# A change to a kernel

A Trainium2 kernel in Tile. Each change is traced through the code before it is run; then its result is given, and at the end why.

## The inputs

From the reference program:

~~~python
D_MODEL = 1024
BATCH = 1
SEQ = 256
DEPTH = 2
HEAD_DIM = 64
FOX_HEADS = 8
FOX_WIDTH = FOX_HEADS * HEAD_DIM
DIFF_HEADS = 4
DIFF_QK_WIDTH = DIFF_HEADS * 2 * HEAD_DIM
DIFF_V_DIM = 2 * HEAD_DIM
DIFF_V_WIDTH = DIFF_HEADS * DIFF_V_DIM
IN_SPLIT_SIZES = (FOX_WIDTH, FOX_WIDTH, FOX_WIDTH, FOX_HEADS, DIFF_QK_WIDTH, DIFF_QK_WIDTH, DIFF_V_WIDTH, D_MODEL, D_MODEL)
IN_SPLIT_POINTS = tuple(int(p) for p in np.cumsum(IN_SPLIT_SIZES)[:-1])
N_IN = int(sum(IN_SPLIT_SIZES))
FOX_V_OFFSET = 2 * FOX_WIDTH
DIFF_V_OFFSET = 3 * FOX_WIDTH + FOX_HEADS + 2 * DIFF_QK_WIDTH
BLOCK_Q = 128
REL_BUCKETS = 32
REL_MAX_DISTANCE = 128
FGATE_BIAS_INIT = 3.0
D_FF = 2816
N_EXPERTS = 8
TOP_K = 2
D_FF_EXPERT = 3584
LN_EPS = 1e-5
SUBLN_EPS = 1e-5
DEEPNORM_ALPHA = (2.0 * DEPTH) ** 0.25
DEEPNORM_BETA = (8.0 * DEPTH) ** -0.25
N_DENSE = (DEPTH + 1) // 2
N_MOE = DEPTH // 2
kernel_name = 'hybrid_fox_diffattn_deepnorm_moe'
~~~

The reference program's inputs, by name, type and shape:

~~~text
x: float32 [1, 256, 1024]
ln_in_g: float32 [1024]
ln_in_b: float32 [1024]
w_in: float32 [2, 1024, 5128]
b_fgate: float32 [2, 8]
lam_q1: float32 [2, 64]
lam_k1: float32 [2, 64]
lam_q2: float32 [2, 64]
lam_k2: float32 [2, 64]
subln_g: float32 [2, 128]
w_branch_fox: float32 [2, 512, 1024]
w_branch_diff: float32 [2, 512, 1024]
w_out: float32 [2, 1024, 1024]
ln_mix_g: float32 [2, 1024]
ln_mix_b: float32 [2, 1024]
rel_bias: float32 [32, 4]
w_ffn_gate_up: float32 [1, 1024, 5632]
w_ffn_down: float32 [1, 2816, 1024]
w_router: float32 [1, 1024, 8]
w_expert_gate_up: float32 [1, 8, 1024, 7168]
w_expert_down: float32 [1, 8, 3584, 1024]
ln_ffn_g: float32 [2, 1024]
ln_ffn_b: float32 [2, 1024]
~~~

## The kernel

This version passes the check below. Parts that the changes do not touch are left out, as marked.

~~~python
import math
from contextlib import ExitStack
import numpy as np
import concourse.bass as bass
from concourse import mybir
F32 = mybir.dt.float32
F32R = mybir.dt.float32r
BF = mybir.dt.bfloat16
I32 = mybir.dt.int32
AF = mybir.ActivationFunctionType
OP = mybir.AluOpType
AX = mybir.AxisListType.X
D = 1024
S = 256
DEPTH = 2
KT = D // 128
FOX = 512
D_FF = 2816
FK = D_FF // 128
NE = 8
FE = 3584
ALPHA = (2.0 * DEPTH) ** 0.25
EPS = 1e-5
BIG = -1e30
C_FQ, C_FK, C_FV, C_FG = 0, 512, 1024, 1536
C_DQ, C_DK, C_DV, C_GA, C_GB = 1544, 2056, 2568, 3080, 4104
PW = 2048
# ... lines 28 to 48 left out
class Body:
    def __init__(self, ctx, tc, a):
        self.tc, self.nc, self.a = tc, tc.nc, a
        self.const = ctx.enter_context(tc.tile_pool(name="const", bufs=1))
        self.wp = ctx.enter_context(tc.tile_pool(name="wp", bufs=3))
        self.keep = ctx.enter_context(tc.tile_pool(name="keep", bufs=2))
        self.dram = ctx.enter_context(tc.tile_pool(name="scr", bufs=1, space=bass.MemoryType.DRAM))
        self.nraw, self.nw = 4, 3
        self.extra, self.turn = None, 0
    def bank(self, tag, bufs):
        return self.ps.tile([128, 512], F32, name=tag, tag=tag, bufs=bufs)
    def side(self, ctx, name):
        return ctx.enter_context(self.tc.tile_pool(name=name, bufs=1, side="right", reuse_waits="tile"))
    def banks(self, ctx, name, **banks):
        self.nb = banks
        self.ps = ctx.enter_context(self.tc.tile_pool(name=name, bufs=1, space=bass.MemoryType.PSUM, reuse_waits="tile"))
    def mm_bank(self):
        return self.bank("mm", self.nb["mm"])
    def tp_bank(self):
        return self.bank("tp", self.nb["tp"])
    def aux_bank(self):
        return self.bank("aux", self.nb["aux"])
    def o_bank(self):
        return self.bank("o", self.nb["o"])
    def sm_bank(self):
        return self.bank("sm", self.nb["sm"])
    def mm(self, out, lhsT, rhs, start, stop):
        self.nc.tensor.matmul(out, lhsT, rhs, start=start, stop=stop)
    def gran(self, name, dt=F32):
        return self.wk.tile([128, 1024], dt, name=name, tag="g", bufs=self.ng)
    def hgran(self, name, dt=F32):
        return self.keep.tile([128, 1024], dt, name=name, tag="hT", bufs=4)
    def hrow(self, name, dt=F32):
        return self.keep.tile([128, D], dt, name=name, tag="h", bufs=4)
    def raw(self):
        pool, n = self.wp, self.nraw
        if self.extra:
            self.turn = (self.turn + 1) % (self.nraw + self.extra[1])
            if self.turn >= self.nraw:
                pool, n = self.extra
        return pool.tile([128, PW], F32, name="raw", tag="raw", bufs=n)
    def piece(self, src, behind=False):
        nc = self.nc
        A, B = src.shape[1], src.shape[2]
        n = A * B
        raw = self.raw()
        nc.sync.dma_start(raw[:, :n].rearrange("p (a b) -> p a b", b=B), src)
        hi = self.wp.tile([128, PW], F32R, name="whi", tag="whi", bufs=self.nw)
        lo = self.wp.tile([128, PW], F32R, name="wlo", tag="wlo", bufs=self.nw)
        with ExitStack() as ctx:
            if behind:
                for ins in self.hold:
                    ctx.enter_context(self.tc.issue_after(ins.ins))
            self.split(hi[:, :n], lo[:, :n], raw[:, :n])
        return (hi[:, :n].rearrange("p (a b) -> p a b", b=B),
                lo[:, :n].rearrange("p (a b) -> p a b", b=B))
    def tok(self, out, xT, k0, w, t, c0, c1, first, last):
        wh, wl = w
        n = wh.shape[1]
        xh, xl = xT
        for i in range(n):
            h = xh(k0 + i, t)
            self.mm(out, h, wh[:, i, c0:c1], first and i == 0, False)
            self.mm(out, h, wl[:, i, c0:c1], False, False)
            self.mm(out, xl(k0 + i, t), wh[:, i, c0:c1], False, last and i == n - 1)
    def feat(self, out, xT, k0, w, c0):
        wh, wl = w
        n = wh.shape[1]
        xh, xl = xT
        for i in range(n):
            h = xh(k0 + i, None)
            self.mm(out, wl[:, i, c0:c0 + 128], h, i == 0, False)
            self.mm(out, wh[:, i, c0:c0 + 128], h, False, False)
            self.mm(out, wh[:, i, c0:c0 + 128], xl(k0 + i, None), False, i == n - 1)
    def split(self, hi, lo, src):
        return (self.nc.scalar.activation(hi, src, AF.Copy),
                self.nc.vector.tensor_sub(lo, src, hi.bitcast(F32)))
    def wide(self, name, gran):
        t = {}
        for part in "hl":
            for half in range(2):
                t[part, half] = gran(name + part + str(half), F32R)
        def get(part):
            def f(kt, tt):
                g = t[part, kt // 4]
                c = (kt % 4) * 256
                if tt is None:
                    return g[:, c:c + 256]
                return g[:, c + tt * 128:c + tt * 128 + 128]
            return f
        return t, (get("h"), get("l"))
    def put_T(self, parts, src, tt):
        b = self.tp_bank()
        for i in range(4):
            self.nc.tensor.transpose(b[:, i * 128:(i + 1) * 128], src[:, i * 128:(i + 1) * 128], self.ident)
        cut = [p.rearrange("p (k s) -> p k s", s=256)[:, :, tt * 128:(tt + 1) * 128] for p in parts]
        return self.split(cut[0], cut[1], b.rearrange("p (k s) -> p k s", s=128))
    def rsqrt(self, v, n):
        nc = self.nc
        y, q, m = (self.keep.tile([128, 4], F32, name=f"rs_{i}", bufs=4)[:, :n] for i in "yqm")
        nc.vector.tensor_scalar(y.bitcast(I32), v.bitcast(I32), -0.5, float(0x5F3759DF), op0=OP.mult, op1=OP.add)
        nc.vector.tensor_scalar(m, v, -0.5, None, op0=OP.mult)
        for _ in range(3):
            if n == 1:
                nc.vector.scalar_tensor_tensor(q, y, m, y, op0=OP.mult, op1=OP.mult)
            else:
                nc.vector.tensor_mul(q, y, y)
                nc.vector.tensor_mul(q, q, m)
            nc.vector.scalar_tensor_tensor(y, q, 1.5, y, op0=OP.add, op1=OP.mult)
        return y
    def gb_load(self, g, b, tag):
        nc = self.nc
        out = []
        for ap in (g, b):
            halves = []
            for hf in range(2):
                x = self.wk.tile([128, 512], F32, name="ln_gb", tag=tag[0], bufs=tag[1])
                nc.sync.dma_start(x, bass.AP(tensor=ap.tensor, offset=ap.offset + hf * 512, ap=[[0, 128], [1, 512]]))
                halves.append(x)
            out.append(halves)
        return out
    def ln_tile(self):
        return self.keep.tile([128, 2, 6], F32, name="ln_st", bufs=4)
    def ln_stats(self, r, st, hf):
        self.nc.vector.bn_stats(out=st[:, hf], in_=r[:, hf * 512:(hf + 1) * 512])
    def ln_apply(self, r, st, gb, then):
        nc = self.nc
        mv = self.keep.tile([128, 2], F32, name="ln_mv")
        nc.vector.bn_aggr(out=mv, in_=st)
        ve = self.keep.tile([128, 1], F32, name="ln_ve")
        nc.vector.tensor_scalar(ve, mv[:, 1:2], EPS, None, op0=OP.add)
        rstd = self.rsqrt(ve, 1)
        for hf in range(2):
            cs = slice(hf * 512, hf * 512 + 512)
            nc.vector.scalar_tensor_tensor(r[:, cs], r[:, cs], mv[:, 0:1], gb[0][hf], op0=OP.subtract, op1=OP.mult)
            nc.vector.scalar_tensor_tensor(r[:, cs], r[:, cs], rstd, gb[1][hf], op0=OP.mult, op1=OP.add)
            last = then(hf)
        return last
    def setup(self):
        nc, a, c = self.nc, self.a, self.const
        pool = nc.gpsimd
        def pattern(name, shape, dt, base_val, cmp, fill, base, step, mult, tag=None):
            if tag:
                x = self.wk.tile([128, 512], dt, name=name, tag=tag, bufs=2)[:, :shape[1]]
            else:
                x = c.tile(shape, dt, name=name)
            pool.memset(x, base_val)
            pool.affine_select(out=x, in_=x, compare_op=cmp, fill=fill, base=base,
                               pattern=[[step, shape[1]]], channel_multiplier=mult)
            return x
# ... lines 199 to 203 left out
        self.identb = c.tile([128, 128], BF, name="identb")
        nc.vector.tensor_copy(self.identb, self.ident)
        self.fold = c.tile([128, 64], F32, name="fold")
        nc.vector.tensor_add(self.fold, self.ident[:, 0:64], self.ident[:, 64:128])
        self.antir = c.tile([128, 128], F32R, name="antir")
        nc.vector.tensor_copy(self.antir, anti)
        self.maskb = c.tile([128, 128], BF, name="maskb")
        nc.vector.tensor_copy(self.maskb, mask)
        self.belowb = c.tile([128, 128], BF, name="belowb")
        nc.vector.tensor_copy(self.belowb, below)
        self.onesb = c.tile([128, 128], BF, name="onesb")
        pool.memset(self.onesb, 1.0)
        self.iota = c.tile([128, 128], F32, name="iota")
        pool.iota(self.iota, pattern=[[1, 128]], base=0, channel_multiplier=0,
                  allow_small_or_imprecise_dtypes=True)
        self.iota2 = c.tile([128, 128], F32, name="iota2")
        pool.iota(self.iota2, pattern=[[0, 2], [1, 64]], base=0, channel_multiplier=0,
                  allow_small_or_imprecise_dtypes=True)
        self.tri8 = c.tile([128, 8, 8], F32, name="tri8")
        pool.memset(self.tri8, 1.0)
# ... lines 224 to 226 left out
        for t in range(2):
            x = c.tile([128, 128], F32, name=f"lx{t}")
            pool.memset(x, 0.0)
            self.lx.append(x)
        self.rows = c.tile([128, 30], F32, name="rows")
        nc.gpsimd.dma_start(self.rows, a["c_rows"])
    def setup_bias(self):
        nc, a, c = self.nc, self.a, self.const
        rel = self.at.tile([32, 4], F32, name="rel", bufs=1)
        nc.gpsimd.dma_start(rel, a["rel_bias"])
        hot = self.wk.tile([128, 512], F32, name="hot", tag="p", bufs=2)
        nc.gpsimd.dma_start(hot[:32, :384], a["c_band"][0:32])
        far = self.wk.tile([128, 512], F32, name="far", tag="p", bufs=2)
        nc.gpsimd.dma_start(far[:4, :384], a["c_band"][32:36])
        b = self.mm_bank()
        self.mm(b[:4, :384], rel, hot[:32, :384], True, True)
        band = self.at.tile([128, 512], F32, name="band", tag="pT", bufs=2)
        nc.vector.tensor_add(band[:4, :384], b[:4, :384], far[:4, :384])
        scr = self.dram.tile([4, 384], F32, name="scr")
        nc.gpsimd.dma_start(scr, band[:4, :384])
# ... lines 247 to 249 left out
        hi = self.at.tile([128, 4, 256], F32R, name="bias_h", bufs=1)
        lo = self.at.tile([128, 4, 256], F32R, name="bias_l", bufs=1)
        self.split(hi.rearrange("p h k -> p (h k)"), lo.rearrange("p h k -> p (h k)"), full)
        self.bias = (hi, lo)
    def mixer_small(self, l):
        nc, a = self.nc, self.a
        def bc(ap, n, name):
            x = self.at.tile([128, n], F32, name=name, bufs=1)
            nc.gpsimd.dma_start(x, bass.AP(tensor=ap.tensor, offset=ap.offset, ap=[[0, 128], [1, n]]))
            return x
# ... lines 260 to 263 left out
        s2 = self.at.tile([128, 2], F32, name="lam_s", bufs=1)
# ... lines 265 to 268 left out
        neg = self.at.tile([128, 1], F32, name="lam_n", bufs=1)
# ... lines 270 to 272 left out
    def forget(self, x):
        nc = self.nc
        def tmp(i):
            return self.at.tile([128, 2, 8], F32, name=f"fg{i}", bufs=1)
# ... lines 277 to 293 left out
        ch = self.wk.tile([128, 512], F32R, name="cum_h", tag="p2", bufs=2)[:, :256]
        cl = self.wk.tile([128, 512], F32, name="cum_l", tag="p2", bufs=2)[:, :256]
        self.split(ch, cl, cum[:, :256])
        r = self.rows
        L = self.at.tile([128, 256], F32R, name="cum_L", bufs=1)
        R = self.at.tile([128, 256], F32, name="cum_R", bufs=1)
# ... lines 300 to 304 left out
        RA = []
# ... lines 306 to 311 left out
    def softmax(self, b, n, w, tag):
        nc = self.nc
        b3 = b.rearrange("p (n w) -> p n w", w=w)
        m = self.at.tile([128, 4], F32, name="sm_m", bufs=4)
        nc.vector.tensor_reduce(m[:, :n], b3, axis=AX, op=OP.max, negate=True)
        p = self.wk.tile([128, 512], F32, name="p", tag=tag, bufs=2)
        s = self.at.tile([128, 4], F32, name="sm_s", bufs=4)
        for i in range(n):
            nc.scalar.activation(p[:, i * w:(i + 1) * w], b3[:, i], AF.Exp, bias=m[:, i:i + 1],
                                 accum_out=s[:, i:i + 1])
        return p, s
    def blocks_T(self, p):
        b = self.tp_bank()
        for i in range(4):
            self.nc.tensor.transpose(b[:, i * 128:(i + 1) * 128], p[:, i * 128:(i + 1) * 128], self.ident)
        pT = self.at.tile([128, 512], F32, name="pT", tag="pT", bufs=2)
        self.nc.scalar.activation(pT, b, AF.Copy)
        return pT
    def mixer(self, l, xT):
# ... lines 331 to 342 left out
        fg = self.at.tile([128, 2, 8], F32, name="fg", bufs=1)
        for t in range(2):
            v["f", t] = self.at.tile([128, 512], F32, name="fv", tag="v", bufs=4)
# ... lines 346 to 349 left out
        def proj(nm, c0, scale):
            qk[nm] = self.gran(nm)
            for i in range(2):
                wpc = self.piece(w[:, :, c0 + 256 * i:c0 + 256 * i + 256])
                b = self.mm_bank()
                for j in range(2):
                    self.feat(b[:, j * 256:(j + 1) * 256], xT, 0, wpc, j * 128)
                nc.scalar.activation(qk[nm][:, i * 512:(i + 1) * 512], b, AF.Copy, scale=scale)
                yield
            qk[nm] = qk[nm].rearrange("p (j s) -> p j s", s=256)
        def values():
            dps = {}
            for i in range(2):
                wpc = self.piece(w[:, 4 * i:4 * i + 4, C_DV:C_DV + 512])
                for t in range(2):
                    if i == 0:
                        dps[t] = self.mm_bank()
                    self.tok(dps[t], xT, 4 * i, wpc, t, 0, 512, i == 0, i == 1)
                yield
            for t in range(2):
                v["d", t] = self.at.tile([128, 512], F32, name="dv", tag="v", bufs=4)
                nc.scalar.activation(v["d", t], dps[t], AF.Copy)
        def beside(main, side, skip):
            for n, _ in enumerate(main):
                if n >= skip:
                    next(side, None)
            for _ in side:
                pass
        for part in (proj("fq", C_FQ, 0.125), proj("fk", C_FK, 1.0)):
            for _ in part:
                pass
        L, RA = self.forget(fg)
        yts = {}
        def y_tile():
            return self.at.tile([128, 512], F32, name="y", tag="y", bufs=2)
        def y_T(half):
            if half not in yts:
                yts[half] = [self.gran("yT", F32R) for _ in range(2)]
            return yts[half]
        def fox():
            for t in range(2):
                o = self.o_bank()
                si = self.at.tile([128, 8], F32, name="fsum", bufs=2)
# ... lines 393 to 422 left out
        def diff():
            for t in range(2):
                o = self.o_bank()
                kw = 128 * (t + 1)
                for g, n in ([(0, 4)] if t == 0 else [(0, 2), (2, 2)]):
                    pp = []
                    for c in range(2):
# ... lines 430 to 437 left out
                        r = self.at.tile([128, 4], F32, name="sm_r", bufs=4)
# ... lines 439 to 458 left out
                ss = self.at.tile([128, 4], F32, name="ss", bufs=2)
# ... lines 460 to 471 left out
        def gating(i):
            for nm, c0 in (("a", C_GA), ("b", C_GB)):
                wpc = self.piece(w[:, :, c0 + 256 * i:c0 + 256 * i + 256])
                b = self.mm_bank()
                for j in range(2):
                    self.feat(b[:, j * 256:(j + 1) * 256], xT, 0, wpc, j * 128)
                nc.scalar.activation(gate[nm, i // 2][:, (i % 2) * 512:(i % 2) * 512 + 512], b, AF.Tanh, scale=0.5)
                yield
        beside(fox(), (z for part in (proj("dk", C_DK, 1.0), proj("dq", C_DQ, 0.125), values()) for z in part), 0)
# ... lines 481 to 487 left out
        for i in range(2):
            wpc = [self.piece(wb[j][:, :, 512 * i:512 * i + 512]) for j in range(2)]
            for jp in range(2):
                parts = []
                for br in range(2):
# ... lines 493 to 495 left out
                    m = self.wk.tile([128, 512], F32, name="mrg", tag=("p", "p2")[br], bufs=2)
# ... lines 497 to 509 left out
        first = nk % 4
# ... lines 511 to 515 left out
        def load(i, hf):
            k0, n = cuts[i]
            pcs[i, hf] = self.piece(w[:, k0:k0 + n, hf * 512:hf * 512 + 512])
        def go(i, hf, t):
            if i == 0:
                ps[t, hf] = self.aux_bank() if hf else self.mm_bank()
            last = i == len(cuts) - 1
            self.tok(ps[t, hf], xT, cuts[i][0], pcs[i, hf], t, 0, 512, i == 0, last)
            if last:
                cs = slice(hf * 512, hf * 512 + 512)
                self.nc.vector.scalar_tensor_tensor(r[t][:, cs], h[t][:, cs], ALPHA, ps[t, hf], op0=OP.mult, op1=OP.add)
                self.ln_stats(r[t], st[t], hf)
        def norm(t):
            if t == 0:
                out.extend(self.wide("hT", self.hgran))
            return self.ln_apply(r[t], st[t], gb,
                                 lambda hf: self.put_T([out[0][p, hf] for p in "hl"], r[t][:, hf * 512:(hf + 1) * 512], t))
# ... lines 533 to 546 left out
    def ffn(self, xT):
# ... lines 548 to 550 left out
        for i in range(11):
# ... lines 552 to 557 left out
            if i == 0:
                pcs = [self.piece(w[:, :, c0:c0 + 256], c0 > 0) for c0 in (0, D_FF)]
                for t in range(2):
# ... lines 561 to 563 left out
                    s = self.wk.tile([128, 512], F32, name="silu", tag="p", bufs=2)
# ... lines 565 to 579 left out
            s = self.wk.tile([128, 512], F32, name="silu", tag="p", bufs=2)
# ... lines 581 to 583 left out
            self.split(hg["h", i // 2][:, cs], hg["l", i // 2][:, cs], s)
        def get(part):
            def f(kt, t):
                c = (kt % 4) * 256 + t * 128
                return hg[part, kt // 4][:, c:c + 128]
            return f
        return get("h"), get("l")
    def route(self, xT, h):
        nc, a = self.nc, self.a
        V = nc.vector
        def small(name, shape, dt=F32):
            return self.wk.tile(shape, dt, name=name, bufs=1)
# ... lines 596 to 602 left out
        sel = small("sel", [128, 16])
        selb = small("selb", [128, 16], BF)
        posm = small("posm", [128, 16])
        cnt = small("cnt", [128, 8])
        hot = [self.wk.tile([128, 9, 128], F32, name=f"hot{t}", bufs=1) for t in range(2)]
        x0 = [self.mm_bank() for _ in range(2)]
        for t in range(2):
            ts = slice(8 * t, 8 * t + 8)
            b = self.aux_bank()
            for kt in range(KT):
                cs = slice(kt * 8, kt * 8 + 8)
                xh, xl = xT[0](kt, t), xT[1](kt, t)
                self.mm(b[:8, :128], wl[:, cs], xh, kt == 0, False)
                self.mm(b[:8, :128], wh[:, cs], xh, False, False)
                self.mm(b[:8, :128], wh[:, cs], xl, False, kt == KT - 1)
            lgT = self.wk.tile([8, 128], F32, name="lgT", bufs=2)
            V.tensor_copy(lgT, b[:8, :128])
            tb = self.aux_bank()
            nc.tensor.transpose(tb[:, 0:8], lgT, self.ident[:8, :8])
            V.tensor_copy(lg[:, t], tb[:, 0:8])
            eq = self.wk.tile([128, 64], F32, name="rk_eq", bufs=2)
            gt = self.wk.tile([128, 64], F32, name="rk_gt", bufs=2)
# ... lines 625 to 630 left out
            rank = self.wk.tile([128, 8], F32, name="rank", bufs=2)
            V.tensor_reduce(rank, gt.rearrange("p (e j) -> p e j", j=8), axis=AX, op=OP.add)
            V.tensor_scalar(selb[:, ts], rank, 2.0, None, op0=OP.is_lt)
            V.tensor_scalar(sel[:, ts], rank, 2.0, None, op0=OP.is_lt)
            pb = self.aux_bank()
            self.mm(pb[:, 0:8], self.belowb, selb[:, ts], True, t == 0)
            if t == 1:
                self.mm(pb[:, 0:8], self.onesb, selb[:, 0:8], False, True)
            V.scalar_tensor_tensor(posm[:, ts], pb[:, 0:8], 1.0, sel[:, ts], op0=OP.add, op1=OP.mult)
            V.tensor_scalar(posm[:, ts], posm[:, ts], -1.0, None, op0=OP.add)
            V.tensor_scalar(hot[t][:, 0], self.iota, posm[:, 8 * t + 7:8 * t + 8], None, op0=OP.is_equal)
            for kt in range(KT):
                self.mm(x0[kt // 4][:, (kt % 4) * 128:(kt % 4) * 128 + 128], h[t][:, kt * 128:(kt + 1) * 128],
                        hot[t][:, 0], t == 0 and kt % 4 == 0, t == 1 and kt % 4 == 3)
        x = [self.hgran("x" + p, F32R) for p in "hl"]
        for q in range(2):
            self.split(x[0][:, q * 512:q * 512 + 512], x[1][:, q * 512:q * 512 + 512], x0[q])
        yield hot, [lambda kt, _, g=g: g[:, kt * 128:(kt + 1) * 128] for g in x]
        pb = self.aux_bank()
        self.mm(pb[:, 0:8], self.onesb, selb[:, 0:8], True, False)
        self.mm(pb[:, 0:8], self.onesb, selb[:, 8:16], False, True)
        V.tensor_copy(cnt, pb[:, 0:8])
        m = small("rt_m", [128, 2])
        V.tensor_reduce(m, lg, axis=AX, op=OP.max, negate=True)
        comb = small("comb", [128, 2, 8])
        for t in range(2):
            nc.scalar.activation(comb[:, t], lg[:, t], AF.Exp, bias=m[:, t:t + 1])
        V.tensor_mul(comb.rearrange("p t e -> p (t e)"), comb.rearrange("p t e -> p (t e)"), sel)
        s = small("rt_s", [128, 2])
        V.tensor_reduce(s, comb, axis=AX, op=OP.add)
        V.reciprocal(s, s)
        V.tensor_tensor(comb, comb, s[:, :, None].to_broadcast([128, 2, 8]), op=OP.mult)
        key = small("key", [128, 8])
        V.scalar_tensor_tensor(key, cnt, 8.0, self.rows[:, 14:22], op0=OP.mult, op1=OP.add)
        cmp = small("cmp", [128, 8, 8])
        V.tensor_tensor(cmp, key[:, None, :].to_broadcast([128, 8, 8]),
                        key[:, :, None].to_broadcast([128, 8, 8]), op=OP.is_gt)
        place = small("place", [128, 8])
        V.tensor_reduce(place, cmp, axis=AX, op=OP.add)
        at = small("at", [128, 8, 8])
        V.tensor_tensor(at, self.iota[:, 0:8, None].to_broadcast([128, 8, 8]),
                        place[:, None, :].to_broadcast([128, 8, 8]), op=OP.is_equal)
        def by_place(name, src):
            x = small("bp_t", [128, 8, 8])
            V.tensor_tensor(x, at, src[:, None, :].to_broadcast([128, 8, 8]), op=OP.mult)
            y = small(name, [128, 8])
            V.tensor_reduce(y, x, axis=AX, op=OP.add)
            return y
        eid = by_place("eid", self.iota[:, 0:8])
        eidi = small("eidi", [128, 8], I32)
        V.tensor_copy(eidi, eid)
        pos = [by_place(f"pos{t}", posm[:, 8 * t:8 * t + 8]) for t in range(2)]
        gates = [by_place(f"gate{t}", comb[:, t]) for t in range(2)]
        cnts = by_place("cnts", cnt)
        over = small("over", [128, 8])
        V.tensor_sub(over, cnts, self.rows[:, 22:30])
        overi = small("overi", [128, 8], I32)
        V.tensor_copy(overi, over)
        mx = small("omax", [128, 1])
        V.tensor_reduce(mx, over, axis=AX, op=OP.max)
        mxi = small("omaxi", [128, 1], I32)
        V.tensor_copy(mxi, mx)
        far = small("far", [128, 2])
        for t in range(2):
            V.tensor_scalar(far[:, t:t + 1], pos[t][:, 1:2], -128.0, None, op0=OP.add)
            for r in range(1, 5):
                V.tensor_scalar(hot[t][:, r], self.iota, pos[t][:, r:r + 1], None, op0=OP.is_equal)
            for r in range(5, 8):
                V.tensor_scalar(hot[t][:, r], self.iota2, pos[t][:, r:r + 1], None, op0=OP.is_equal)
            V.tensor_scalar(hot[t][:, 8], self.iota2, far[:, t:t + 1], None, op0=OP.is_equal)
        yield eidi, pos, gates, overi, mxi
    def gather(self, h, hot, idx, packed):
        w = 64 if packed else 128
        if packed:
            x = self.hgran("xp", F32R).rearrange("p (k s) -> p k s", s=128)
        else:
            x = [self.hgran("x" + p, F32R) for p in "hl"]
        for q in range(2):
            bk = self.aux_bank()
            for i in range(4):
                kt = 4 * q + i
                for t in range(2):
                    self.mm(bk[:, i * w:(i + 1) * w], h[t][:, kt * 128:(kt + 1) * 128], hot[t][:, idx, :w],
                            t == 0, t == 1)
            if packed:
                ks = slice(4 * q, 4 * q + 4)
                self.split(x[:, ks, 0:64], x[:, ks, 64:128], bk[:, :256].rearrange("p (k s) -> p k s", s=64))
            else:
                cs = slice(q * 512, q * 512 + 512)
                self.split(x[0][:, cs], x[1][:, cs], bk)
        if packed:
            return lambda kt: x[:, kt]
        return [lambda kt, _, g=g: g[:, kt * 128:(kt + 1) * 128] for g in x]
    def tile_mm(self, out, packed, x, k0, w, c0, first, last):
        if not packed:
            return self.tok(out, x, k0, w, 0, c0, c0 + 512, first, last)
        n = w[0].shape[1]
        for i in range(n):
            for j, part in enumerate(w):
                self.mm(out, x(k0 + i), part[:, i, c0:c0 + 512], first and i + j == 0, last and i == n - 1 and j == 1)
    def hidden(self, bks, packed, slots):
        nc = self.nc
        pool, tag, n_buf = slots
        if not packed:
            s = self.wk.tile([128, 512], F32, name="silu", tag="silu", bufs=4)
# ... lines 736 to 740 left out
            h = [pool.tile([128, 512], F32R, name="eh", tag=tag, bufs=n_buf) for _ in range(2)]
            self.split(h[0], h[1], tb)
            return h
        tb = self.tp_bank()
        for n, bk in enumerate(bks):
            s = self.wk.tile([128, 512], F32, name="rows", tag="silu", bufs=4)
            nc.scalar.activation(s, bk, AF.Copy)
            for i in range(4):
                self.mm(tb[:, 256 * n + i * 64:256 * n + (i + 1) * 64], s[:, i * 128:(i + 1) * 128], self.fold, True, True)
        s = self.wk.tile([128, 512], F32, name="silu", tag="silu", bufs=4)[:, :256]
        nc.scalar.activation(s, tb[:, :256], AF.Silu)
        nc.vector.tensor_mul(s, s, tb[:, 256:512])
        h = pool.tile([128, 512], F32R, name="eh", tag=tag, bufs=n_buf).rearrange("p (k s) -> p k s", s=128)
        self.split(h[:, :, 0:64], h[:, :, 64:128], s.rearrange("p (k s) -> p k s", s=64))
        return h
    def job(self, wg, wd, tiles, gates, place, hot, acc, banks):
        nc = self.nc
        hid = [[] for _ in tiles]
        dn = {}
        backs = []
        up_bank, dn_bank, out_bank = banks
        def up(c):
            bks = [[] for _ in tiles]
            for j, c0 in enumerate((512 * c, FE + 512 * c)):
                for i in range(2):
                    wpc = self.piece(wg(i, c0))
                    for n, (packed, x, _, _) in enumerate(tiles):
                        if i == 0:
                            bks[n].append(up_bank())
                        self.tile_mm(bks[n][-1], packed, x(), 4 * i, wpc, 0, i == 0, i == 1)
                    if i + j == 2:
                        for n, (packed, _, _, slots) in enumerate(tiles):
                            hid[n].append(self.hidden(bks[n], packed, slots))
                    yield 1
        def down(hf, i):
            wpc = self.piece(wd(hf, i))
            for n, (packed, _, _, _) in enumerate(tiles):
                hs = hid[n]
                if packed:
                    x = lambda kt: hs[kt // 4][:, kt % 4]
                else:
                    x = [lambda kt, _, p=p: hs[kt // 4][p][:, (kt % 4) * 128:(kt % 4) * 128 + 128] for p in range(2)]
                if i == 0:
                    dn[n] = dn_bank()
                self.tile_mm(dn[n], packed, x, 4 * i, wpc, 0, i == 0, i == 6)
            yield 1
        def end(hf):
            ys = []
            for n in range(len(tiles)):
                y = [self.wk.tile([128, 512], F32R, name="y", tag="y", bufs=self.ny) for _ in range(2)]
                self.split(y[0], y[1], dn[n])
                ys.append(y)
            last = 2 * len(tiles) - 1
            cs = slice(hf * 512, hf * 512 + 512)
            for t in range(2):
                bk = out_bank()
                k = 0
                for n in range(len(tiles)):
                    for part in ys[n]:
                        self.mm(bk, backs[n][:, t * 128:(t + 1) * 128], part, k == 0, k == last)
                        k += 1
                nc.vector.scalar_tensor_tensor(acc[t][:, cs], bk, gates()[t][:, place:place + 1], acc[t][:, cs],
                                               op0=OP.mult, op1=OP.add)
            yield 0
        def ups():
            for c in range(7):
                yield from up(c)
        def back():
            for n, (packed, _, idx, _) in enumerate(tiles):
                tb = self.tp_bank()
                for t in range(2):
                    nc.tensor.transpose(tb[:, t * 128:(t + 1) * 128], hot[t][:, idx], self.ident)
                x = self.wk.tile([128, 256], F32R, name="back", tag="back", bufs=3)
                nc.scalar.activation(x, tb[:, :256], AF.Copy)
                backs.append(x)
        def downs():
            for hf in range(2):
                for i in range(7):
                    yield from down(hf, i)
                    if hf == 0 and i == 2:
                        back()
                yield from end(hf)
        return ups(), downs()
    def moe(self, ctx, h, xT, g, b):
        nc, a, tc = self.nc, self.a, self.tc
        wg = a["w_expert_gate_up"][0]
        wd = a["w_expert_down"][0]
        def weights(e):
            if isinstance(e, int):
                sg, sd = wg[e], wd[e]
                sg = sg.rearrange("(k p) n -> p k n", p=128)
                sd = sd.rearrange("(k p) n -> p k n", p=128)
            else:
                sg = wg[bass.ds(e, 1)].rearrange("o (k p) n -> p (o k) n", p=128)
                sd = wd[bass.ds(e, 1)].rearrange("o (k p) n -> p (o k) n", p=128)
            return (lambda i, c0: sg[:, 4 * i:4 * i + 4, c0:c0 + 512]), (lambda hf, i: sd[:, 4 * i:4 * i + 4, hf * 512:hf * 512 + 512])
        def lazy(idx, packed, *slots):
            box = []
            def get():
                if not box:
                    box.append(self.gather(h, hot, idx, packed))
                return box[0]
            return packed, get, idx, slots
        ps1 = ExitStack()
        self.banks(ps1, "experts_ps", mm=4, tp=1, aux=3)
        one = self.mm_bank, self.aux_bank, self.mm_bank
        eh = self.wk, "eh", self.neh
        routing = self.route(xT, h)
        hot, x0 = next(routing)
        first = (False, lambda: x0, 0, eh)
        acc = []
        for t in range(2):
            y = self.hrow(f"acc{t}")
            nc.vector.tensor_scalar(y, h[t], ALPHA, None, op0=OP.mult)
            acc.append(y)
        late = {}
        up, down = self.job(*weights(NE - 1), [first], lambda: late["gates"], 0, hot, acc, one)
        for _ in range(4):
            next(up)
        eidi, pos, gates, overi, mxi = next(routing)
        late["gates"] = gates
        eid = {}
        def make(place, tiles, banks):
            eid[place] = nc.sync.value_load(eidi[0:1, place:place + 1], min_val=0, max_val=NE - 1)
            return self.job(*weights(eid[place]), tiles, lambda: gates, place, hot, acc, banks)
        def run(*steps):
            for part in steps:
                for _ in part:
                    pass
        def merge(x, y, nx, ny):
            i = j = 0
            more = [True, True]
            while any(more):
                k = 0 if more[0] and (not more[1] or i <= j) else 1
                n = next((x, y)[k], None)
                if n is None:
                    more[k] = False
                else:
                    i, j = i + (n / nx if k == 0 else 0), j + (n / ny if k == 1 else 0)
        for place in (2, 3, 4):
            run(up)
            tile = lazy(place, False, *eh)
            tile[1]()
            run(down)
            up, down = make(place, [tile], one)
        run(up)
        self.later.close()
        self.extra = None
        slots = self.side(self.later, "group")
        tiles = {1: [lazy(1, False, *eh), lazy(8, True, slots, "far", 7)]}
        for place in (5, 6, 7):
            tiles[place] = [lazy(place, True, slots, "near", 8)]
        for place in (1, 5):
            for x in tiles[place]:
                x[1]()
        run(down)
        ps1.close()
        self.banks(ctx, "group_ps", mm=4, sm=3, tp=1)
        self.aux_bank = self.sm_bank
        big = make(1, tiles[1], (self.mm_bank,) * 3)
        def small():
            for place in (5, 6, 7):
                up, down = make(place, tiles[place], (self.sm_bank,) * 3)
                yield from up
                for n, x in enumerate(down):
                    if n == 4 and place < 7:
                        tiles[place + 1][0][1]()
                    yield x
        merge((z for part in big for z in part), small(), 42, 126)
        self.overflow(h, hot, pos, gates, overi, mxi, weights, eid, acc)
        gb = self.gb_load(g, b, ("eh", self.neh))
        for t in range(2):
            st = self.ln_tile()
            for hf in range(2):
                self.ln_stats(acc[t], st, hf)
            def store(hf):
                cs = slice(hf * 512, hf * 512 + 512)
                nc.sync.dma_start(a["out"][t * 128:(t + 1) * 128, cs], acc[t][:, cs])
            self.ln_apply(acc[t], st, gb, store)
    def overflow(self, h, hots, pos, gates, overi, mxi, weights, eid, acc):
        nc, tc = self.nc, self.tc
        n = nc.values_load(mxi[0:1, 0:1], min_val=-S, max_val=S)
        with tc.If(n > 0):
            for place, base in ((0, 128), (1, 192), (2, 128), (3, 128), (5, 64), (6, 64), (7, 64)):
                more = nc.values_load(overi[0:1, place:place + 1], min_val=-S, max_val=S)
                with tc.If(more > 0):
                    self.rest(h, pos, gates, weights(NE - 1 if place == 0 else eid[place]), place, base, acc)
    def rest(self, h, pos, gates, w, place, base, acc):
        nc = self.nc
        wg, wd = w
        col = self.wk.tile([128, 2], F32, name="o_col", bufs=1)
        hot = []
        hb = self.tp_bank()
        for t in range(2):
            nc.vector.tensor_scalar(col[:, t:t + 1], pos[t][:, place:place + 1], -float(base), None, op0=OP.add)
            x = self.wk.tile([128, 512], F32, name="o_hot", tag="eh", bufs=self.neh)
            nc.vector.tensor_scalar(x[:, :128], self.iota, col[:, t:t + 1], None, op0=OP.is_equal)
            nc.tensor.transpose(hb[:, t * 128:(t + 1) * 128], x[:, :128], self.ident)
            hot.append(x)
        back = self.wk.tile([128, 256], F32, name="o_back", tag="back", bufs=3)
        nc.vector.tensor_copy(back, hb[:, :256])
        xT = self.hgran("o_xT")
        for q in range(2):
            bk = self.mm_bank()
            for i in range(4):
                kt = 4 * q + i
                for t in range(2):
                    self.mm(bk[:, i * 128:(i + 1) * 128], h[t][:, kt * 128:(kt + 1) * 128], hot[t][:, :128],
                            t == 0, t == 1)
            nc.scalar.activation(xT[:, q * 512:(q + 1) * 512], bk, AF.Copy)
        hT = []
        for c in range(7):
            bks = []
            for c0 in (512 * c, FE + 512 * c):
                bk = self.mm_bank()
                for i in range(2):
                    raw = self.raw()
                    w3 = raw[:, :2048].rearrange("p (a b) -> p a b", b=512)
                    nc.sync.dma_start(w3, wg(i, c0))
                    for k in range(4):
                        kt = 4 * i + k
                        self.mm(bk, xT[:, kt * 128:(kt + 1) * 128], w3[:, k], kt == 0, kt == KT - 1)
                bks.append(bk)
            s = self.wk.tile([128, 512], F32, name="silu", tag="silu", bufs=4)
# ... lines 965 to 969 left out
            x = self.wk.tile([128, 512], F32, name="o_h", tag="eh", bufs=self.neh)
            nc.scalar.activation(x, tb, AF.Copy)
            hT.append(x)
        for hf in range(2):
            dn = self.aux_bank()
            for i in range(7):
                raw = self.raw()
                w3 = raw[:, :2048].rearrange("p (a b) -> p a b", b=512)
                nc.sync.dma_start(w3, wd(hf, i))
                for k in range(4):
                    self.mm(dn, hT[i][:, k * 128:(k + 1) * 128], w3[:, k], i + k == 0, i == 6 and k == 3)
            cs = slice(hf * 512, hf * 512 + 512)
            y = self.wk.tile([128, 512], F32, name="o_y", tag="eh", bufs=self.neh)
            nc.scalar.activation(y, dn, AF.Copy)
            for t in range(2):
                bk = self.mm_bank()
                self.mm(bk, back[:, t * 128:(t + 1) * 128], y, True, True)
                nc.vector.scalar_tensor_tensor(acc[t][:, cs], bk, gates[t][:, place:place + 1], acc[t][:, cs],
                                               op0=OP.mult, op1=OP.add)
    def run(self, stop=None):
        with ExitStack() as early, ExitStack() as extra:
            with ExitStack() as ctx:
                self.ng = 11
                self.wk = ctx.enter_context(self.tc.tile_pool(name="dense", bufs=2))
                self.banks(ctx, "dense_ps", mm=3, tp=2, aux=2, o=1)
                self.at = self.side(early, "att")
                self.early, self.later = early, extra
                h, hT = self.dense(stop)
            if stop is not None:
                return h
            with ExitStack() as ctx:
                self.neh, self.ny = 14, 3
                self.wk = ctx.enter_context(self.tc.tile_pool(name="experts", bufs=2, reuse_waits="tile"))
                self.moe(ctx, h, hT, self.a["ln_ffn_g"][1], self.a["ln_ffn_b"][1])
    def dense(self, stop):
        nc, a = self.nc, self.a
        x = a["x"][0]
        xs = []
        for t in range(2):
            r = self.hrow("h")
            nc.sync.dma_start(r, x[t * 128:(t + 1) * 128, :])
            xs.append(r)
            if t == 0:
                gb = self.gb_load(a["ln_in_g"], a["ln_in_b"], ("gb", 4))
        self.setup()
        h = []
        tt, hT = self.wide("hT", self.hgran)
        for t in range(2):
            st = self.ln_tile()
            for hf in range(2):
                self.ln_stats(xs[t], st, hf)
            last = self.ln_apply(xs[t], st, gb, lambda hf: self.put_T([tt[p, hf] for p in "hl"], xs[t][:, hf * 512:(hf + 1) * 512], t))
            h.append(xs[t])
            if t == 0:
                self.hold = last
        self.setup_bias()
        for l in range(DEPTH):
            mT, wo = self.mixer(l, hT)
            h, hT = self.out_norm(h, mT, wo, KT, a["ln_mix_g"][l], a["ln_mix_b"][l])
            if stop == ("mix", l):
                return h, hT
            if l == 0:
                fT = self.ffn(hT)
                wd = a["w_ffn_down"][0].rearrange("(k p) n -> p k n", p=128)
                h, hT = self.out_norm(h, fT, wd, FK, a["ln_ffn_g"][l], a["ln_ffn_b"][l])
                if stop == ("ffn", l):
                    return h, hT
        return h, hT
_INS = ["x", "ln_in_g", "ln_in_b", "w_in", "b_fgate", "lam_q1", "lam_k1", "lam_q2", "lam_k2", "subln_g",
# ... lines 1039 to 1041 left out
def kernel(**inputs):
    import concourse.bacc as _bacc
    import concourse.tile as _tile
    from concourse.bass_utils import run_bass_kernel_spmd as _run
    nc = _bacc.Bacc("TRN2", target_bir_lowering=False, num_devices=1)
    arrays, aps = {}, {}
    band, rows = constants()
    for name, arr in [(n, np.ascontiguousarray(inputs[n])) for n in _INS] + [("c_band", band), ("c_rows", rows)]:
        arrays["in_" + name] = arr
        aps[name] = nc.dram_tensor("in_" + name, arr.shape, mybir.dt.from_np(arr.dtype), kind="ExternalInput").ap()
    aps["out"] = nc.dram_tensor("out", (S, D), F32, kind="ExternalOutput").ap()
    with _tile.TileContext(nc, schedule_with_timeline_sim=True) as tc:
        with ExitStack() as ctx:
            Body(ctx, tc, aps).run()
    r = _run(nc, [arrays], core_ids=[0])
    return r.results[0]["out"].reshape(1, S, D)
~~~

## The check

Each version is built for the chip and then run in the instruction-level simulator with its race detector on. The run must end, and the outputs must be finite and agree with the reference within bounds. A version can fail by a data race, a semaphore race, a deadlock, NaN or inf, wrong values, a read of memory that it has not written, or a refusal by the build. The simulator fills memory that was never written with NaN and refuses most reads of bytes that still belong to an earlier tile. Tile gives a tile its slot at its first write; tiles of one tag take their slots in the order in which the code first writes them, while other ready work may be reordered; a deadlock over slots is found when the kernel is built. The race detector takes semaphore waits and drains, with what follows from them, as order. Queue order serves between TensorE's matmuls and transposes, except in the row-tile case below; on another engine it does not order a compute instruction's write after an earlier compute instruction's read, whatever the distance. It also counts as data races, when nothing orders them, two engines on one PSUM bank and 32-partition quadrant, reads included; two matmuls from different row tiles of one tiling mode into one bank and quadrant; and two Pool instructions in which different Q7 cores both read or both write the same 16 partitions, the cores being counted from each operand's start partition. A wait on an engine's compute instruction covers its earlier compute instructions. Most reads of SBUF or PSUM bytes last written under another tensor's name are refused, padding included.

## Change 1, to the kernel above

~~~diff
--- before.py
+++ after.py
@@ -70,8 +70,6 @@
         return self.bank("aux", self.nb["aux"])
     def o_bank(self):
         return self.bank("o", self.nb["o"])
-    def sm_bank(self):
-        return self.bank("sm", self.nb["sm"])
     def mm(self, out, lhsT, rhs, start, stop):
         self.nc.tensor.matmul(out, lhsT, rhs, start=start, stop=stop)
     def gran(self, name, dt=F32):
@@ -781,14 +779,14 @@
                 else:
                     x = [lambda kt, _, p=p: hs[kt // 4][p][:, (kt % 4) * 128:(kt % 4) * 128 + 128] for p in range(2)]
                 if i == 0:
-                    dn[n] = dn_bank()
-                self.tile_mm(dn[n], packed, x, 4 * i, wpc, 0, i == 0, i == 6)
+                    dn[hf, n] = dn_bank()
+                self.tile_mm(dn[hf, n], packed, x, 4 * i, wpc, 0, i == 0, i == 6)
             yield 1
         def end(hf):
             ys = []
             for n in range(len(tiles)):
                 y = [self.wk.tile([128, 512], F32R, name="y", tag="y", bufs=self.ny) for _ in range(2)]
-                self.split(y[0], y[1], dn[n])
+                self.split(y[0], y[1], dn[hf, n])
                 ys.append(y)
             last = 2 * len(tiles) - 1
             cs = slice(hf * 512, hf * 512 + 512)
@@ -801,7 +799,6 @@
                         k += 1
                 nc.vector.scalar_tensor_tensor(acc[t][:, cs], bk, gates()[t][:, place:place + 1], acc[t][:, cs],
                                                op0=OP.mult, op1=OP.add)
-            yield 0
         def ups():
             for c in range(7):
                 yield from up(c)
@@ -819,8 +816,9 @@
                     yield from down(hf, i)
                     if hf == 0 and i == 2:
                         back()
-                yield from end(hf)
-        return ups(), downs()
+                    if hf == 1 and i == 1:
+                        end(0)
+        return ups(), downs(), lambda: end(1)
     def moe(self, ctx, h, xT, g, b):
         nc, a, tc = self.nc, self.a, self.tc
         wg = a["w_expert_gate_up"][0]
@@ -841,72 +839,75 @@
                     box.append(self.gather(h, hot, idx, packed))
                 return box[0]
             return packed, get, idx, slots
-        ps1 = ExitStack()
-        self.banks(ps1, "experts_ps", mm=4, tp=1, aux=3)
-        one = self.mm_bank, self.aux_bank, self.mm_bank
+        self.banks(ctx, "experts_ps", mm=4, tp=1, aux=3)
         eh = self.wk, "eh", self.neh
         routing = self.route(xT, h)
         hot, x0 = next(routing)
-        first = (False, lambda: x0, 0, eh)
         acc = []
         for t in range(2):
             y = self.hrow(f"acc{t}")
             nc.vector.tensor_scalar(y, h[t], ALPHA, None, op0=OP.mult)
             acc.append(y)
-        late = {}
-        up, down = self.job(*weights(NE - 1), [first], lambda: late["gates"], 0, hot, acc, one)
-        for _ in range(4):
-            next(up)
+        got = {}
+        eid = {0: NE - 1}
+        tiles = {0: [(False, lambda: x0, 0, eh)]}
+        for place in (2, 3, 4):
+            tiles[place] = [lazy(place, False, *eh)]
+        def chain(places, banks):
+            end = None
+            for k, place in enumerate(places):
+                if place:
+                    eid[place] = nc.sync.value_load(got["eidi"][0:1, place:place + 1], min_val=0, max_val=NE - 1)
+                up, down, next_end = self.job(*weights(eid[place]), tiles[place], lambda: got["gates"], place, hot, acc, banks)
+                for n, z in enumerate(up):
+                    if n == 1 and end:
+                        end()
+                    yield z
+                for n, z in enumerate(down):
+                    if n == 4 and k + 1 < len(places):
+                        tiles[places[k + 1]][0][1]()
+                    yield z
+                end = next_end
+            yield end
+        def run(steps, n=None):
+            for z in steps:
+                if callable(z):
+                    return z
+                if n is not None:
+                    n -= 1
+                    if n == 0:
+                        return
+        def merge(x, y, nx, ny, lead):
+            i = j = 0
+            while i < nx or j < ny:
+                if i < nx and i * (ny - lead) <= j * nx:
+                    i += 1
+                    yield next(x)
+                else:
+                    j += 1
+                    yield next(y)
+        one = chain((0, 2, 3, 4), (self.mm_bank, self.aux_bank, self.mm_bank))
+        run(one, 4)
         eidi, pos, gates, overi, mxi = next(routing)
-        late["gates"] = gates
-        eid = {}
-        def make(place, tiles, banks):
-            eid[place] = nc.sync.value_load(eidi[0:1, place:place + 1], min_val=0, max_val=NE - 1)
-            return self.job(*weights(eid[place]), tiles, lambda: gates, place, hot, acc, banks)
-        def run(*steps):
-            for part in steps:
-                for _ in part:
-                    pass
-        def merge(x, y, nx, ny):
-            i = j = 0
-            more = [True, True]
-            while any(more):
-                k = 0 if more[0] and (not more[1] or i <= j) else 1
-                n = next((x, y)[k], None)
-                if n is None:
-                    more[k] = False
-                else:
-                    i, j = i + (n / nx if k == 0 else 0), j + (n / ny if k == 1 else 0)
-        for place in (2, 3, 4):
-            run(up)
-            tile = lazy(place, False, *eh)
-            tile[1]()
-            run(down)
-            up, down = make(place, [tile], one)
-        run(up)
+        got["gates"], got["eidi"] = gates, eidi
+        run(one, 4 * 42 - 4 - 6)
         self.later.close()
         self.extra = None
         slots = self.side(self.later, "group")
-        tiles = {1: [lazy(1, False, *eh), lazy(8, True, slots, "far", 7)]}
+        tiles[1] = [lazy(1, False, *eh), lazy(8, True, slots, "far", 7)]
         for place in (5, 6, 7):
-            tiles[place] = [lazy(place, True, slots, "near", 8)]
+            tiles[place] = [lazy(place, True, slots, "near", 7)]
         for place in (1, 5):
             for x in tiles[place]:
                 x[1]()
-        run(down)
-        ps1.close()
-        self.banks(ctx, "group_ps", mm=4, sm=3, tp=1)
-        self.aux_bank = self.sm_bank
-        big = make(1, tiles[1], (self.mm_bank,) * 3)
-        def small():
-            for place in (5, 6, 7):
-                up, down = make(place, tiles[place], (self.sm_bank,) * 3)
-                yield from up
-                for n, x in enumerate(down):
-                    if n == 4 and place < 7:
-                        tiles[place + 1][0][1]()
-                    yield x
-        merge((z for part in big for z in part), small(), 42, 126)
+        last = run(one)
+        big = chain((1,), (self.mm_bank,) * 3)
+        small = chain((5, 6, 7), (self.aux_bank,) * 3)
+        for n, z in enumerate(merge(big, small, 43, 127, 8)):
+            if n == 1:
+                last()
+            if callable(z):
+                z()
         self.overflow(h, hot, pos, gates, overi, mxi, weights, eid, acc)
         gb = self.gb_load(g, b, ("eh", self.neh))
         for t in range(2):
@@ -998,7 +999,7 @@
             if stop is not None:
                 return h
             with ExitStack() as ctx:
-                self.neh, self.ny = 14, 3
+                self.neh, self.ny = 14, 4
                 self.wk = ctx.enter_context(self.tc.tile_pool(name="experts", bufs=2, reuse_waits="tile"))
                 self.moe(ctx, h, hT, self.a["ln_ffn_g"][1], self.a["ln_ffn_b"][1])
     def dense(self, stop):
~~~

### Trace

1. The diff in order.
 - `sm_bank` goes, and with it the PSUM tag "sm".
 - `down` and `end` key the down banks as `dn[hf, n]`. `end` loses `yield 0` and becomes a plain function.
 - `downs` calls `end(0)` at hf=1, i=1. `job` returns `lambda: end(1)` as a third value.
 - `moe` keeps one PSUM pool, mm=4, tp=1, aux=3. `make` is replaced by `chain`, with `got`, `eid`, `tiles`, and new `run` and `merge`. The group gathers move to after down step 8 of place 4. "near" goes 8 → 7.
 - `ny` goes 3 → 4.

2. Step counts. `up(c)` yields 4 times over 7 values of c, giving 28. `downs` yields 14, so a job has 42 steps. `chain((0, 2, 3, 4), ...)` yields 168 ones and then `yield end`. `run(one, 4)` takes place 0's `up(0)`, as the four `next(up)` calls did. `run(one, 4 * 42 - 4 - 6)` takes 158 more, to step 162, which is 126+36: 28 ups and 8 downs of place 4. The generator rests after hf=1, i=0. Does the `return` inside the `for` close it? No, the name `one` still holds it. `run(one)` then takes 6 steps and the callable, which becomes `last`.

3. `merge` with nx=43, ny=127, lead=8 compares `i * 119 <= j * 43`. Big has 42+1 yields, small 126+1. First trip: i=0, j=0, big. Second: 119 <= 0 is false, so small, and n=1 calls `last()`. Middle: i=31 needs 3689 <= 43j, so j=86. Last of big: i=42 needs 4998 <= 43j, so j=117. Can small be drawn a 128th time? With j=127 the right side is 5461, above 4998, so big would be chosen; with i=43 the loop requires j<127. Neither `next` overruns. Both final closures arrive as `z` and are called before `self.overflow`.

4. Names and late values. Place 0 stores `eid = {0: NE - 1}` and does no `value_load`. Place 2 starts at step 43, after `got["gates"], got["eidi"] = gates, eidi`. The first use of `got["gates"]` is place 0's `end(0)`, also after step 4. The gather for place 2 follows place 0's down n=4, overall step 33, and reads `hot[t][:, 2]`, which the second `next(routing)` wrote. `tiles[1]` and the places 5 to 7 are set before `chain((1,), ...)` is first drawn. `eid[1]`, `[5]`, `[6]`, `[7]` are filled before `overflow` reads them.

5. Tag aux, three slots, in the first chain. At down n=4, `dn[0,0]` is live and the gather takes two more: three at most. At hf=1, `dn[0,0]` and `dn[1,0]` are live until `end(0)`. Does the moved group gather fit at step 162? Two aux tiles are live with later readers, and three gathers each ask twice. Every `bk` is read by its own split before the next is needed, and that split waits for nothing in `dn`. One free slot serves all six in turn, so no cycle.

6. Tag mm, four slots. At a transition, `if n == 1 and end: end()` finds only the next gate bank live; two out banks make three, then the up bank comes. At `last()`, big has two open gate banks and the outs take two: exactly four. The out banks are read by `scalar_tensor_tensor` before big step 3 asks for two more. In big's downs, `dn[0,0]`, `dn[0,1]`, `dn[1,0]`, `dn[1,1]` are four live. `end(0)` first splits the hf=0 pair, after which its out banks get those slots. All waits point at earlier code.

7. Tag aux in the small chain. During `last()`, place 4's `dn[1,0]` and small's gate bank are live, and the outs are mm. Place 5's end in place 6: previous `dn[1,0]` and the new gate bank are live; the split frees the first before both outs are required. The out tiles are finished before the up bank is asked for. At down n=4, one dn plus two gather banks make three. At `end(0)` two dn are live, one freed by its split. It fits.

8. Open accumulation groups. Do delayed groups now share a bank? Each `dn[hf, n]` comes from its own `dn_bank()` at i==0, and every bank is one 2 KiB tile. The Trainium skill's PSUM page says `first_mm` clears bits over the whole bank on the quadrants written; with one live tile per bank nothing foreign is cleared.

9. SBUF tags.
 - "y": big's end writes four tiles and reads all in both t loops; `ny` is 4, and each end is traced whole, so no other y is live.
 - "back", three slots: place 4's is released at `last()`. Big's two are written on resuming at j=86, where place 6's end has just been issued. Place 7's comes at its down step 3, making three.
 - "near": place 5 makes seven `eh`. Place 6's first hidden comes at its step 4, after all of place 5's down reads, so seven slots suffice. "far" is used by one job.
 - "eh": an unpacked job makes 14, and the next job's first comes after all earlier downs.
 - "hT", four slots: places 1 (two), 8 and 5 take four; place 4's inputs are dead since its ups ended. Place 6 gathers at place 5's down, when x of place 5 is dead.

10. Does `end(0)` read a finished sum? `dn[0, n]` got its last matmul at hf=0, i=6, and `end(0)` comes after the hf=1, i=1 step. `end(1)` comes after i=6 of hf=1. `backs` is filled after i==2 of hf=0. `hid[n]` is a list per job, since `chain` draws a fresh `job`. The `acc` additions only change order, a rounding matter.

11. Space. Each new y slot is 512 × 4 = 2048 bytes, and "near" gives back 2048, so the group phase is unchanged. Before `self.later.close()`, the experts pool is 2048 bytes larger beside the extra raw pool. That pool's count is on left-out lines. Its slots are 8192 bytes each. The old group pool was 15 × 2048 = 30720 bytes and fitted there, so three extra slots (24576) would leave room for the growth; four could be tight. The total cannot be formed from printed lines.

12. Removed waits. The closing of `ps1` and opening of `group_ps` is gone, so no bank passes between those two pools; tile releases in one pool cover reuse. PSUM totals 4+1+3 = 8 banks, legal. `self.aux_bank` in `gather` and `rest` resolves to the method with `nb["aux"]` = 3. No printed line still calls `sm_bank`.

13. Weighing. No certain fault was found. The riskiest new access is the group gather with two down banks open, closed by each `bk` being split before the next needs the single free aux slot. After it comes big's fourfold mm use, closed by the splits at the head of `end`. What remains is the unseen extra pool's size against 2 KiB more. The forecast is a pass.

Verdict before the run: it passes the check (chance of passing: 84 in 100).

### Result

The version passed the check.

## Why change 1 passed

A near version deadlocked:

~~~text
DeadlockException: Deadlock detected!
Tile y_13048 (needed by I-13050, InstTensorTensor from kernel.py::123) is waiting for a slot of tag 'y' (without tag= or offset=, a tile's tag is its name) of pool 'experts' (bufs=3); all of that tag's slots are held by y_13043, y_13044, y_13047.
Tile mm_13057 (needed by I-13058, InstMatmult from kernel.py::74) is waiting for a slot of tag 'mm' (without tag= or offset=, a tile's tag is its name) of pool 'experts_ps' (bufs=4); all of that tag's slots are held by mm_12345, mm_12889, mm_12902, mm_13051.
If the tiles on a line above must be live at the same time, raise bufs= for their tag or give some of them another tag.
[cut]
~~~

From that version to this one:

~~~diff
--- before.py
+++ after.py
@@ -897,5 +897,5 @@
         tiles[1] = [lazy(1, False, *eh), lazy(8, True, slots, "far", 7)]
         for place in (5, 6, 7):
-            tiles[place] = [lazy(place, True, slots, "near", 8)]
+            tiles[place] = [lazy(place, True, slots, "near", 7)]
         for place in (1, 5):
             for x in tiles[place]:
@@ -1000,5 +1000,5 @@
                 return h
             with ExitStack() as ctx:
-                self.neh, self.ny = 14, 3
+                self.neh, self.ny = 14, 4
                 self.wk = ctx.enter_context(self.tc.tile_pool(name="experts", bufs=2, reuse_waits="tile"))
                 self.moe(ctx, h, hT, self.a["ln_ffn_g"][1], self.a["ln_ffn_b"][1])
~~~

The closest point is big's `end(0)`, which now runs after the hf=1, i=1 step. `dn[1, 0]` and `dn[1, 1]` already hold two of the four mm banks, so both out banks depend on the splits freeing `dn[0, 0]` and `dn[0, 1]`. Each of big's ends first writes four "y" tiles, and both `t` passes read all four. `self.neh, self.ny = 14, 4` lets both splits finish without any out matmul.

The near version had three y slots. Its message shows y_13048, needed by a tensor-tensor instruction (likely the lo half of the second split), waiting behind y_13043, y_13044 and y_13047. The mm holders are likely `dn[0, 1]`, still unread by the lo half of that split, then `dn[1, 0]`, `dn[1, 1]` and the first out bank, mm_13051. The second out bank, mm_13057, cannot open. Its matmuls are the last readers of y_13043, so no y slot is freed and the cycle closes.

Three y slots sufficed in the earlier kernel because `end` ran before the next half's down banks opened. Both out banks could then open beside the two old down banks, so the first y tile could be released. The rule comes from the code and the message: the fourth y must get a slot without needing a fifth mm bank.

On a chip. No chip run of this version is shown, and a pass in the simulator leaves that open.

The trace in hindsight. The forecast was right. Step 9 decided it with "`ny` is 4", together with step 6's count of four live down banks and the splits that free the hf=0 pair. Neither step joined the two tags into the cycle that three y slots would make.

Step 13 ranks "The riskiest new access is the group gather"; the point the near run shows breaking is big's `end(0)`, which step 13 placed second. The other counts hold on recounting: 162 = 126 + 36, j = 86 and 117, and three "back" tiles.

Step 11 rested on left-out lines for the extra raw pool's size; the passing build settles that space doubt. The pass also settles the slot doubts of steps 5 to 7 for the simulator build.

To carry over. When a step that empties accumulation banks is moved past the opening of the next ones, count the SBUF tiles and PSUM banks it needs together. Check that its copies can all finish before its own matmuls need a freed bank.
